# A change to a kernel

A Trainium2 kernel in raw Bass. Each change is traced through the code before it is run; then its result is given, and at the end why.

## The inputs

From the reference program:

~~~python
D_MODEL = 1024
BATCH = 1
SEQ = 256
DEPTH = 1
N_MEM = 256
EPS = 1e-6
NEG = -1e30
A_HEADS = 16
A_HEAD_DIM = 64
A_WIDTH = A_HEADS * A_HEAD_DIM
MOBA_BLOCK = 256
MOBA_TOPK = 3
MOBA_Q_CHUNK = 32
ROPE_THETA = 10000.0
B_HEADS = 8
B_KEY_DIM = 128
B_VAL_DIM = D_MODEL // B_HEADS
B_KEY_WIDTH = B_HEADS * B_KEY_DIM
B_VAL_WIDTH = B_HEADS * B_VAL_DIM
HGRN_CHUNK = 64
X_HEADS = 4
X_HEAD_DIM = D_MODEL // X_HEADS
FFN_HIDDEN = ((8 * D_MODEL + 3 * 256 - 1) // (3 * 256)) * 256
IN_WIDTHS = (A_WIDTH, A_WIDTH, A_WIDTH, B_KEY_WIDTH, B_KEY_WIDTH, B_VAL_WIDTH, B_VAL_WIDTH, D_MODEL, D_MODEL)
IN_WIDTH = A_WIDTH * 3 + B_KEY_WIDTH * 2 + B_VAL_WIDTH * 2 + D_MODEL * 2
DEPTH_2 = 2
CTX_LEN = 256
GRID_W = 64
N_MIXERS = 2
N_LAYERS_A = (DEPTH_2 + 1) // 2
N_LAYERS_B = DEPTH_2 // 2
BRANCH_WIDTH = D_MODEL
DA_HEAD_DIM = 64
DA_HEADS = BRANCH_WIDTH // (2 * DA_HEAD_DIM)
DA_QK_WIDTH = DA_HEADS * 2 * DA_HEAD_DIM
DA_IN_WIDTH = 2 * DA_QK_WIDTH + 2 * BRANCH_WIDTH
def setup_inputs(seed=0):
    out = dict(first_inputs(seed))
    for name, value in second_inputs(seed + 1).items():
        if name != "x":
            out[name + "_2"] = value
    return out
def setup_inputs(seed=0):
    import zlib
    import numpy as np
    out = dict(_drawn_inputs(seed))
    spreads = {}
    factors = {'norm_mix_g': 5.298,
     'hgrn_lb_logits': 2.695,
     'hgrn_norm_g': 7.691,
     'norm_x_g': 8.0,
     'norm_mem_g': 8.0,
     'norm_ffn_g': 3.948,
     'final_norm_g': 2.808,
     'ada_b_2': 2.678,
     'post_g_2': 2.721,
     'a_subln_g_2': 3.35,
     'b_qk_g_2': 8.0}
    for name, (base, spread) in spreads.items():
        noise = np.random.default_rng([zlib.crc32(name.encode()), seed]).standard_normal(out[name].shape)
        drawn = base * np.exp(spread * noise) if base else spread * noise
        out[name] = __import__('jax').numpy.asarray(drawn.astype(out[name].dtype))
    for name, factor in factors.items():
        out[name] = (out[name] * factor).astype(out[name].dtype)
    return out
~~~

## The kernel

This version passes the check below. Parts that the changes do not touch are left out, as marked.

~~~python
import math
from contextlib import ExitStack
import numpy as np
import concourse.bass as bass
from concourse import mybir
F32 = mybir.dt.float32
F32R = mybir.dt.float32r
I32 = mybir.dt.int32
U32 = mybir.dt.uint32
ALU = mybir.AluOpType
ACT = mybir.ActivationFunctionType
AX_X = mybir.AxisListType.X
P = 128
T = 256
D = 1024
DT = D // P
EPS = 1e-6
NEG = -1e30
FFN = 2816
FT = FFN // P
A_HEADS, A_HD = 16, 64
B_HEADS = 8
X_HEADS, X_HD = 4, 256
# ... lines 24 to 29 stand in the diff
PI_B = float(np.float32(int((TWO_PI - PI_A) * 2 ** 20) / 2 ** 20))
PI_C = TWO_PI - PI_A - PI_B
ROUND = 1.5 * 2 ** 23
PI_F = 3.1415925
# ... lines 34 to 40 stand in the diff
NCOLS = _at
RAW, HL, LOOK = 7, 4, 3
NLIN = 3
def program(nc, dram, out_dram):
    ctx = ExitStack()
    with ctx:
# ... lines 47 to 49 left out
        def place(name, shape, dt=F32, offset=None):
            n = int(np.prod(shape[1:])) * 4
            if offset is None:
                offset = at[0]
                at[0] += (n + 31) // 32 * 32
            return nc.alloc_sbuf_tensor_at(name, shape, dt, offset=offset)
        raw = place("w_raw", [P, RAW, DT * P])
# ... lines 57 to 60 left out
        def slab(name, i, shape, dt=F32, extra=0):
            return place(name, [P] + shape, dt, slab0 + i * SLAB + extra)
# ... lines 63 to 73 left out
        causal = place("causal", [P, 2 * P])
        hmask_at = at[0]
        hmask = place("hmask", [P, LEVELS, P], U32)
        tab2 = place("tab2", [P, 4, T], F32, hmask_at)
# ... lines 78 to 84 stand in the diff
        coef = place("coef", [P, 4, 8])
        assert at[0] <= 229368, at[0]
        xT = slab("xT", 0, [DT, T])
        XH, XL = slab("XH", 1, [DT, T], F32R), slab("XL", 2, [DT, T], F32R)
# ... lines 89 to 102 left out
        hres = slab("hres", 3, [DT, T])
        NH, NL = slab("NH", 5, [DT, T], F32R), slab("NL", 6, [DT, T], F32R)
        QX = slab("QX", 7, [DT, T])
        CH, CL = slab("CH", 8, [DT, T], F32R), slab("CL", 9, [DT, T], F32R)
# ... lines 107 to 112 stand in the diff
        ZH, ZL = slab("ZH", 8, [DT, 2 * T], F32R), slab("ZL", 6, [DT, 2 * T], F32R)
        Y2 = slab("Y2", 12, [DT, 2 * T])
        QB = slab("QB", 10, [DT, T])
        KB = slab("KB", 11, [GQ_KV, 2 * T])
# ... lines 117 to 126 left out
        def sem(name):
            return ctx.enter_context(nc.semaphore(name))
# ... lines 129 to 135 stand in the diff
        const_in, x_in, mem_in, x_again, ctx_in, tab_in = (sem(n) for n in
                                                            ("const_in", "x_in", "mem_in", "x_again", "ctx_in", "tab_in"))
        tables = sem("tables")
        tables_act = sem("tables_act")
        tables_pe = sem("tables_pe")
        sq_ready, sq_used = sem("sq_ready"), sem("sq_used")
        ms_ready, rt_ready = sem("ms_ready"), sem("rt_ready")
        diag_ready, bc_ready, rstd_ready = sem("diag_ready"), sem("bc_ready"), sem("rstd_ready")
        op_hi, op_ready = sem("op_hi"), sem("op_ready")
        u_ready = sem("u_ready")
        res_ready = sem("res_ready")
        half_done = sem("half_done")
        gate_in, silu_done = sem("gate_in"), sem("silu_done")
        hg_dec, hg_k = sem("hg_dec"), sem("hg_k")
        rot_ready, roped = sem("rot_ready"), sem("roped")
        scored, maxed, exped, probs_ready = (sem(n) for n in ("scored", "maxed", "exped", "probs_ready"))
        transposed, pt_ready, pv_done, heads_out = (sem(n) for n in ("transposed", "pt_ready", "pv_done", "heads_out"))
        gates_ready = sem("gates_ready")
        hg_qk, hg_scored, hg_taken, hg_att, hg_pv, hg_out = (sem(n) for n in
                                                             ("hg_qk", "hg_scored", "hg_taken", "hg_att", "hg_pv", "hg_out"))
        gate_used = sem("gate_used")
        dve_chain, act_chain = sem("dve_chain"), sem("act_chain")
        stored = sem("stored")
        def col(name, i=0):
            return cols[:, COLS[name][0] + i:COLS[name][0] + i + 1]
        def colr(name):
            a, n = COLS[name]
            return cols[:, a:a + n]
        steps = []
        tiles = []
        n_lin = [0]
        n_split = [0]
        n_ada = [0]
        n_z = [0]
        rot_uses = []
        stage_last = {}
        lin_of = {}
        pending = []
# ... lines 174 to 177 left out
        def lin_step(stage, t, kts, feat, op, width, evac, kind="split", part=None):
            pieces = []
            for tt in ([t] if feat else [t, t + 1]):
                k = 0
# ... lines 182 to 193 stand in the diff
            g = n_lin[0]
            n_lin[0] += 1
            stage_last[stage] = g
            slot = len(rot_uses)
            if evac[0] == "silu":
                rot_uses.append(("lin", g + 1))
                n_gate[0] += 1
            elif evac[0] == "zgate":
                n_z[0] += 1
                rot_uses.append(("z", n_z[0]))
            if part == 0:
                n_half[0] += 1
            pos = n_split[0]
            s = {"g": g, "pieces": pieces, "feat": feat, "op": op, "w": width, "evac": evac, "part": part,
                 "t": t, "stage": stage, "pos": pos, "kind": kind, "kts": kts, "half": n_half[0],
                 "slot": slot, "z": n_z[0], "gate": n_gate[0], "first_slot": None if feat or kind != "split" else (pos - 2) % HL}
            assert feat or (pos % 2 == 0)
            if evac[0] == "qk3":
                s["sq"] = new_sq(evac[3], 0, None, width // P, 1)
                lin_sq[0] = s["sq"]
            s["later"] = defer[0]
            steps.append(("lin", s))
            lin_of[stage, t] = g
            if defer[0]:
                pending.append(s)
        def operand(H, L, wide=False, ops=None):
            return {"H": H, "L": L, "wide": wide, "ops": ops}
# ... lines 221 to 229 left out
        def sq_step(N, k, src, K=DT, after=None, kind="sq"):
# ... lines 231 to 252 left out
        def gain_step(k, src, gain, H, L, after=None):
            n_op[0] += 1
# ... lines 255 to 267 stand in the diff
            return n_res[0]
        lin_sq = [None]
        n_norm, n_sq, n_bc, n_op, n_hi, n_u, n_res, n_gate, n_half = ([0] for _ in range(9))
        units = []
        combos = []
        groups = []
        n_rope = [0]
        def rope_step(dst, halves, cos, sin, after_g=None, after_res=None):
            steps.append(("rope", {"r": n_rope[0], "dst": dst, "half": halves, "cos": cos, "sin": sin,
# ... lines 277 to 286 stand in the diff
                cb["c"] = len(combos)
                combos.append(cb)
                for u in cb["units"]:
# ... lines 290 to 329 left out
        def feat8(stage, op, evac, width=T, kts=DT, fill=None):
# ... lines 331 to 410 left out
        for i in range(2 * ROUNDS):
# ... lines 412 to 415 left out
            if kv:
                n, t, ev, feat = kv.pop(0)
# ... lines 418 to 426 stand in the diff
                hg_norm(i - ROUNDS)
        evac_pending()
        defer[0] = False
# ... lines 430 to 436 stand in the diff
            n_op[0] += 1
# ... lines 438 to 456 stand in the diff
        q_todo = list(range(8))
        def q_x():
            lin_step("q_x", q_todo.pop(0), DT, True, op3, T, ("R", QX, N3))
        q_x()
# ... lines 461 to 466 stand in the diff
                        for s in range(2) for k in range(2)]}
            pv = []
# ... lines 469 to 472 left out
            return {"units": [u], "blocks": [(0, 0), (128, 256), (256, 128), (384, 384)], "out": (0, 128), "pv": pv,
                    "copies": [(slice(0, 512), probsT, slice(0, 512))], "first": True, "last": True,
                    "evac": ("split", [(CH[:, 2 * h + dv, :], CL[:, 2 * h + dv, :], slice(dv * 256, dv * 256 + 256))
                                       for dv in range(2)])}
        def fill_x():
# ... lines 478 to 495 stand in the diff
        rt_step(NP[1])
        ops_c = []
        def ctx_norm():
# ... lines 499 to 505 stand in the diff
            steps.append(("final", {"N": N5, "k": k, "res_n": n_res[0]}))
# ... lines 507 to 510 left out
        ops2 = [n_op[0] - DT + k + 1 for k in range(DT)]
# ... lines 512 to 521 stand in the diff
                lin_step("v_2", t, DT, False, W2, 2 * T, ("tok", V2, t, None), "split", part)
# ... lines 523 to 528 stand in the diff
            for part in range(3):
                us = []
# ... lines 531 to 639 left out
        for part in range(2):
# ... lines 641 to 668 left out
        splits = [t for t in tiles if t["kind"] == "split"]
        assert n_norm[0] <= 40
        done_groups = seen_rt = seen_bc = seen_c = 0
        for kind, s in steps:
# ... lines 673 to 686 left out
        w_out_pos = max(s["pos"] for k, s in steps if k == "lin" and s["stage"] == "w_out")
        def after_lin(eng, g):
            for b in range(NLIN):
                uses = len(range(b, g + 1, NLIN))
# ... lines 691 to 699 stand in the diff
        def source_ready(eng, after, first):
            if after is None:
                eng.wait_ge(x_in, 16)
            elif after == "mem":
                eng.wait_ge(mem_in, 16)
            elif after == "ctx":
                eng.wait_ge(ctx_in, 16)
            elif after[0] == "hg":
                eng.wait_ge(hg_out, after[1])
            elif after[0] == "g":
                after_lin(eng, after[1])
            elif after[0] == "res":
                eng.wait_ge(res_ready, after[1])
            elif after[0] == "heads":
                eng.wait_ge(heads_out, after[1])
# ... lines 715 to 723 left out
        def landed(eng, tile):
            eng.wait_ge(w_landed[tile["i"] % RAW], 16 * (tile["i"] // RAW + 1))
        def rot_free(eng, slot):
            if slot >= 2:
                kind, n = rot_uses[slot - 2]
                if kind == "rope":
                    eng.wait_ge(roped, n)
                elif kind == "z":
                    eng.wait_ge(gate_used, n)
                else:
                    eng.wait_ge(lin_out[n % NLIN], n // NLIN + 1)
        block = ctx.enter_context(nc.Block())
        @block.sync
        def _(sp):
            sp.dma_start(cols[:, :], dram["cols"]).then_inc(cols_in, 16)
            sp.dma_start(xT[:, :, :], dram["xT"]).then_inc(x_in, 16)
            for name, dst in (("positions", rot[:, 0, 0:T].bitcast(I32)), ("ident", ident[:, :]),
                              ("ones", ones[:, :]), ("causal", causal[:, :]), ("hmask", hmask[:, :, :])):
                sp.dma_start(dst, dram[name]).then_inc(const_in, 16)
            def load(tile):
                i = tile["i"]
                if i >= RAW:
                    old = tiles[i - RAW]
                    if old["kind"] == "split":
# ... lines 748 to 754 stand in the diff
            for tile in tiles:
                load(tile)
            sp.wait_ge(res_ready, last_res)
            sp.dma_start(out_dram, X2[:, :, :]).then_inc(stored, 16)
            sp.wait_ge(stored, 16)
        @block.tensor
        def _(pe):
# ... lines 762 to 771 left out
            def products(s):
                g = s["g"]
# ... lines 774 to 788 stand in the diff
                    after_lin(pe, stage_last["br_hgrn"])
                if s["stage"] == "ffn_out":
                    after_lin(pe, stage_last["up"])
                if s["stage"] in ("w_out0", "w_out1"):
                    pe.wait_ge(gate_used, s["z"])
                op, W = s["op"], s["w"]
                H, L, wide = op["H"], op["L"], op["wide"]
# ... lines 796 to 805 left out
                for tile in s["pieces"]:
# ... lines 807 to 811 left out
                    for k in range(tile["n"]):
# ... lines 813 to 815 left out
                        first, final = kk == 0, kk == s["kts"] - 1
# ... lines 817 to 820 left out
                        last = nc.tensor.matmul(bank[:, 0:W], wl, moving(H, kk), start=False, stop=final)
# ... lines 822 to 826 left out
                for tt in tts:
                    o = bank[:, tt % 2 * 2 * P:(tt % 2 + 1) * 2 * P]
                    for k in range(DT):
# ... lines 830 to 834 left out
                        last = nc.tensor.matmul(o, xl, wh, start=False, stop=(k == DT - 1))
                if s["part"] == 0:
                    last.then_inc(half_done, 1)
                else:
                    last.then_inc(w_used, 2)
            def sq(s):
# ... lines 841 to 847 left out
                for tt in range(s["tts"]):
                    last = nc.tensor.matmul(sum_bank[:, 2 * tt:2 * tt + 2], sqr[:, s["m"] % 2, tt * P:(tt + 1) * P],
                                            ones[:, 0:2], start=(s["k"] == 0 and tt == 0),
                                            stop=(s["k"] == s["K"] - 1 and tt == s["tts"] - 1))
                last.then_inc(sq_used, 1)
            def bc(s):
# ... lines 854 to 860 stand in the diff
                    .then_inc(bc_ready, 1)
            def score(u):
# ... lines 863 to 870 left out
                for c0, w, q_, k_, st, sp_ in u["mm"]:
                    last = nc.tensor.matmul(sc_bank[i % 2][:, c0:c0 + w], q_, k_, start=st, stop=sp_)
                last.then_inc(scored, 1)
            def transp(cb):
# ... lines 875 to 878 left out
                src = probs[:, cb["units"][-1]["u"] % 4, :]
                for c0, d0 in cb["blocks"]:
                    last = nc.tensor.transpose(pt_bank[:, d0:d0 + P], src[:, c0:c0 + P], ident[:, :])
                last.then_inc(transposed, 1)
            def values(cb):
# ... lines 884 to 887 left out
                for c0, w, v_, b, st, sp_ in cb["pv"]:
                    moving = probsT[:, cb["c"] % 2, b[0]:b[0] + b[1]] if isinstance(b, tuple) else b
                    last = nc.tensor.matmul(o_bank[r0:r0 + m, c0:c0 + w], v_, moving, start=st, stop=sp_)
                last.then_inc(pv_done, 1)
            def hform(s):
# ... lines 893 to 903 left out
                for h in range(4):
# ... lines 905 to 913 left out
                    else:
                        last = nc.tensor.matmul(b[:, o:o + P], kv_[:, 0:P], qv[:, P:2 * P], start=True, stop=True)
                last.then_inc(hg_scored, 1)
            def hvalues(s):
# ... lines 918 to 920 left out
                for h in range(4):
# ... lines 922 to 927 left out
                    last = nc.tensor.matmul(b[:, o + P:o + 2 * P], v_[1], probs[:, h // 2, o + P:o + 2 * P],
                                            start=False, stop=True)
                    if h % 2:
                        last.then_inc(hg_pv, 1)
# ... lines 932 to 937 left out
        def _(pool):
            nc.gpsimd.memset(mhalf[:, :], -0.5).then_inc(pool_const, 1)
            pool.wait_ge(pool_const, 1)
            for kind, s in steps:
# ... lines 942 to 946 left out
                if kind == "load_mem":
                    pool.wait_ge(sq_ready, DT)
                    pool.wait_ge(op_ready, DT)
                    pool.dma_start(memT[:, :, :], dram["memT"]).then_inc(mem_in, 16)
                if kind == "load_again":
# ... lines 952 to 959 stand in the diff
                    pool.wait_ge(hg_dec, s["grp"] * LEVELS + r - 1)
                    pool.wait_ge(hg_scored, i - 1)
                    half, _f, Bv, _q, kv_, _qd, kd = half_views(i)
                    w = 2 * half if i < 4 else half
                    nc.gpsimd.tensor_tensor(kd[:, :, 0:w], kv_[:, :, 0:w], Bv[:, :, 0:w], ALU.mult).then_inc(hg_k, 1)
        @block.scalar
        def _(act):
            chained = [0]
            split_done = [0]
            scal = nc.scalar
            def chain(ins):
                chained[0] += 1
                ins.then_inc(act_chain, 1)
                act.wait_ge(act_chain, chained[0])
            def split(upto, stream):
                for i in range(split_done[0], min(upto, len(splits))):
# ... lines 976 to 979 left out
                    if i >= HL:
                        act.wait_ge(w_used, i - HL + 1)
                    n = tile["n"] * P
                    scal.copy(w_hi[:, i % HL, 0:n], raw[:, tile["i"] % RAW, 0:n]).then_inc(w_hi_ready, 1)
                    split_done[0] = i + 1
# ... lines 985 to 997 stand in the diff
                    act.wait_ge(sq_used, m - 1)
                dst = sqr[:, m % 2, 0:W]
                if len(src.shape) == 3:
                    dst = dst.rearrange("p (h t) -> p h t", h=src.shape[1])
                scal.activation(dst, src, ACT.Square).then_inc(sq_ready, 1)
# ... lines 1003 to 1005 left out
            def linear(s):
                g, ev, t, W = s["g"], s["evac"], s["t"], s["w"]
                bank = lin[g % NLIN]
                free = lin_out[g % NLIN]
                if ev[0] == "act":
                    lin_done(act, s)
                    scal.copy(ev[1][:, t, 0:W], bank[:, 0:W]).then_inc(free, 1)
                elif ev[0] == "tok":
                    lin_done(act, s)
                    cs = slice(t * P, (t + 2) * P)
                    if ev[3] is None:
                        a = 0 if s["part"] is None else 2 * s["part"]
                        scal.copy(ev[1][:, a:a + 2, cs], bank[:, :].rearrange("p (t n) -> p t n", t=2)).then_inc(free, 1)
                    else:
                        n = ev[3]["n"]
                        act.wait_ge(rt_ready, ev[3]["rti"] + 1)
                        for tt in range(2):
                            ins = scal.activation(ev[1][:, tt, cs], bank[:, tt * 2 * P:(tt + 1) * 2 * P], ACT.Copy,
# ... lines 1024 to 1049 left out
            def shift(s):
                if s["pos"]:
                    act.wait_ge(w_used, s["pos"])
                for k in range(DT):
                    act.wait_ge(u_ready, s["u0"] + k + 1)
                    scal.activation(s["H"][:, s["st"], k, :], probs[:, k % 2, 0:T], ACT.Identity,
                                    bias=ada[:, 24 * s["layer"] + k, s["st"]:s["st"] + 1]).then_inc(op_hi, 1)
            def rope(s):
# ... lines 1058 to 1063 left out
                for p0 in range(0, P, 2 * hf):
                    scal.mul(rot[p0:p0 + hf, r % 2, 0:T], s["dst"][p0 + hf:p0 + 2 * hf, :], -1.0)
                    ins = scal.copy(rot[p0 + hf:p0 + 2 * hf, r % 2, 0:T], s["dst"][p0:p0 + hf, :])
                ins.then_inc(rot_ready, 1)
            def score(u):
# ... lines 1069 to 1072 left out
                for j, (c0, w, mask) in enumerate(u["segs"]):
                    dst = probs[:, i % 4, c0:c0 + w]
                    ins = scal.activation(dst, dst if mask is not None else sc_bank[i % 2][:, c0:c0 + w], ACT.Exp,
                                          bias=stat[:, 0, i % 4, j:j + 1],
                                          scale=u["scale"] if u["rt"] is None else stat[:, 3, i % 4, 0:1],
                                          accum_out=stat[:, 1, i % 4, j:j + 1])
                ins.then_inc(exped, 1)
            def transp(cb):
# ... lines 1081 to 1086 stand in the diff
                        dst = dst[:, cb["c"] % 2, cs]
                    else:
                        src = src.rearrange("p (a n) -> p a n", a=dst.shape[1])
                    scal.copy(dst, src).then_inc(pt_ready, 1)
            def hvalues(s):
                for j in range(2):
                    act.wait_ge(hg_pv, 2 * s["grp"] + j + 1)
                    a = 4 * s["grp"] + 2 * j
# ... lines 1095 to 1101 stand in the diff
                    for tile in s["pieces"]:
                        split(pos + LOOK, tile["i"])
                        pos += tile["kind"] == "split"
# ... lines 1105 to 1110 stand in the diff
        def _(dve):
            chained = [0]
            split_done = [0]
            vec = nc.vector
            def chain(ins):
                chained[0] += 1
                ins.then_inc(dve_chain, 1)
                dve.wait_ge(dve_chain, chained[0])
            def split(upto, stream):
                for i in range(split_done[0], min(upto, len(splits))):
# ... lines 1121 to 1125 left out
                    if i >= HL:
                        dve.wait_ge(w_used, i - HL + 1)
# ... lines 1128 to 1131 left out
            def setup(s):
# ... lines 1133 to 1149 left out
                vec.tensor_tensor(lamt[0:64, 0:2], lp[:, :, 0], lp[:, :, 1], ALU.mult).then_inc(tables, 1)
                l0 = cols[:, COLS["lb"][0]:COLS["lb"][0] + 8]
                l1 = cols[:, COLS["lb"][0] + 8:COLS["lb"][0] + 16]
# ... lines 1153 to 1159 stand in the diff
                chain(vec.tensor_scalar(lbt[:, 3, :], lbt[:, 0, :], -1.0, 1.0, ALU.mult, ALU.add))
                chain(vec.tensor_sub(lamt[:, 4:5], lamt[:, 3:4], lamt[:, 2:3]))
                vec.tensor_scalar(lamt[:, 4:5], lamt[:, 4:5], -LAM_INIT, None, ALU.add).then_inc(tables, 1)
            def two_parts(H, L, src):
# ... lines 1164 to 1171 left out
            def evacuate(s):
                if "bc" in s:
                    bc(s["bc"])
                g, ev, t, W = s["g"], s["evac"], s["t"], s["w"]
                bank = lin[g % NLIN]
                free = lin_out[g % NLIN]
# ... lines 1178 to 1186 stand in the diff
                    vec.tensor_mul(rot[:, s["slot"] % 2, 0:W], bank[:, 0:W], r_of(ev[2], W)).then_inc(free, 1)
                elif ev[0] == "up":
# ... lines 1189 to 1192 left out
                    two_parts(FH[:, t, :], FL[:, t, :], r).then_inc(free, 1)
                elif ev[0] == "zgate":
                    O_, H, L = ev[1:]
# ... lines 1196 to 1198 left out
                    two_parts(H[:, t, :], L[:, t, :], r).then_inc(gate_used, 1)
                elif ev[0] == "gate_a":
                    dve.wait_ge(gates_ready, 5)
                    vec.tensor_mul(ga[:, t, :], ga[:, t, :], bank[:, 0:W]).then_inc(free, 1)
                elif ev[0] == "gate_b":
                    chain(vec.tensor_mul(gb[:, t, :], gb[:, t, :], bank[:, 0:W]))
                    chain(vec.tensor_add(gb[:, t, :], gb[:, t, :], ga[:, t, :]))
                    two_parts(GH[:, t, :], GL[:, t, :], gb[:, t, :]).then_inc(free, 1)
                elif ev[0] == "add":
                    dve.wait_ge(x_again, 16)
                    vec.tensor_add(ev[1][:, t, :], ev[1][:, t, :], bank[:, 0:W]).then_inc(free, 1)
# ... lines 1210 to 1214 left out
            def bc(s):
# ... lines 1216 to 1222 left out
                vec.tensor_tensor(diag[:, 0:w, :], i_, r, ALU.mult).then_inc(diag_ready, 1)
                dve.wait_ge(bc_ready, s["r"] + 1)
                vec.tensor_copy(rstd[:, s["r"] % 2, 0:s["w"]], sum_bank[:, 0:s["w"]]).then_inc(rstd_ready, 1)
            def cosr(s):
                dve.wait_ge(tables_act, 1)
# ... lines 1228 to 1231 left out
            def gain(s):
                dve.wait_ge(op_hi, s["hi"])
                vec.scalar_tensor_tensor(s["L"], s["src"], col(s["gain"], s["k"]), s["H"].bitcast(F32), ALU.mult,
                                         ALU.subtract).then_inc(op_ready, 1)
            def shift(s):
                r = r_of(s["N"], T)
                j0, st = 24 * s["layer"], s["st"]
# ... lines 1239 to 1247 stand in the diff
                    if k < DT:
                        if k >= 2:
                            dve.wait_ge(op_ready, s["op0"] + k - 1)
                        vec.scalar_tensor_tensor(probs[:, k % 2, 0:T], s["src"][:, k, :], coef[:, 0, k:k + 1], r,
                                                 ALU.mult, ALU.mult).then_inc(u_ready, 1)
# ... lines 1253 to 1255 left out
                        vec.scalar_tensor_tensor(s["L"][:, st, j, :], probs[:, j % 2, 0:T], ada[:, j0 + j, st:st + 1],
                                                 s["H"][:, st, j, :].bitcast(F32), ALU.add, ALU.subtract)\
                            .then_inc(op_ready, 1)
            def post(s):
                k, st = s["k"], s["st"]
                r = r_of(s["N"], s["N"]["w"])[:, st * T:(st + 1) * T]
                if k == 0:
                    after_lin(dve, stage_last["w_out1" if s["layer"] else "w_out0"])
                    j0 = 24 * s["layer"]
                    if s["res_n"] > 1:
                        dve.wait_ge(res_ready, s["res_n"] - 1)
                    dve.wait_ge(transposed, s["combos"])
                    chain(vec.tensor_mul(coef[:, 1, :], ada[:, j0 + 16:j0 + 24, st], colr(f"post{s['layer']}")))
# ... lines 1269 to 1271 left out
            def final(s):
# ... lines 1273 to 1275 left out
                vec.scalar_tensor_tensor(X2[:, k, :], hres[:, k, :], col("final", k), r_of(s["N"], T), ALU.mult,
                                         ALU.mult).then_inc(res_ready, 1)
# ... lines 1278 to 1403 left out
            def htake(s):
# ... lines 1405 to 1415 left out
                for j in range(2):
                    if r <= LEVELS:
                        m = hmask[:, r - 1:r, :] if r else ident[:, :].bitcast(U32).rearrange("p (a n) -> p a n", a=1)
                        m = m.broadcast_to([P, 4, P])
                        ins = vec.copy_predicated(probs[:, j, :].rearrange("p (a n) -> p a n", n=P), m,
                                                  banks[j][:, :].rearrange("p (a n) -> p a n", n=P))
                    else:
                        ins = vec.tensor_copy(probs[:, 2, 2 * j * P:(2 * j + 2) * P].rearrange("p (a n) -> p a n", n=P),
                                              banks[j][:, :].rearrange("p (a n) -> p a n", n=2 * P)[:, :, 0:P])
                ins.then_inc(hg_taken, 1)
# ... lines 1426 to 1428 left out
            pos = stream = 0
            for kind, s in steps:
                if kind == "lin":
                    for tile in s["pieces"]:
                        split(pos + LOOK, tile["i"])
                        pos += tile["kind"] == "split"
# ... lines 1435 to 1440 stand in the diff
    k, n = w.shape
    return np.ascontiguousarray(w.reshape(k // P, P, n // P, P).transpose(2, 1, 0, 3).reshape(n // P, P, k))
def feature_major(x):
    return np.ascontiguousarray(x.T.reshape(DT, P, -1).transpose(1, 0, 2))
# ... lines 1445 to 1465 left out
def kernel(**inputs):
# ... lines 1467 to 1470 left out
    vec = np.zeros((P, NCOLS), np.float32)
    def put(name, rows):
        at, n = COLS[name]
        vec[:rows.shape[1], at:at + n] = rows.T
# ... lines 1475 to 1481 stand in the diff
    put("invfreq", const.pop("invfreq").reshape(1, P))
    arrays = dict(const)
    arrays["cols"] = vec
# ... lines 1485 to 1494 left out
    cut(a["w_in"][0], ("q_a", "k_a", "v_a", "q_b", "f_b", "i_b", "og_b", "g_a", "g_b"), [D] * 9)
    cut(a["wkv_x"][0], ("k_x", "v_x"), [D] * 2)
    cut(a["w_ffn_in"][0], ("gate", "up"), [FFN] * 2)
# ... lines 1498 to 1504 stand in the diff
    out = nc.dram_tensor("out", (P, DT, T), F32, kind="ExternalOutput").ap()
    program(nc, dram, out)
    r = run_bass_kernel_spmd(nc, [{f"in_{n}": v for n, v in arrays.items()}], core_ids=[0])
    got = r.results[0]["out"]
    return np.ascontiguousarray(got.transpose(1, 0, 2).reshape(D, T).T).reshape(1, T, D)
~~~

## The check

Each version is built for the chip and then run in the instruction-level simulator with its race detector on. The run must end, and the outputs must be finite and agree with the reference within bounds. A version can fail by a data race, a semaphore race, a deadlock, NaN or inf, wrong values, a read of memory that it has not written, or a refusal by the build. The simulator fills memory that was never written with NaN and refuses most reads of bytes that still belong to an earlier tile.

## Change 1, to the kernel above

~~~diff
--- before.py
+++ after.py
@@ -24,6 +24,7 @@
 DA_HEADS, DA_HD = 8, 64
 GQ_HEADS, GQ_KV, GQ_HD = 8, 2, 128
 LAM_INIT = 0.8 - 0.6 * math.exp(-0.3 * 0)
+ADA_TILES = 48
 LEVELS = 7
 TWO_PI = 2 * math.pi
 PI_A = 6.28125
@@ -34,7 +35,7 @@
 COLS = {}
 _at = 0
 for _name, _n in [("norm_mix", 8), ("hgrn", 8), ("norm_x", 8), ("norm_mem", 8), ("norm_ffn", 8),
-                  ("final", 8), ("pre0", 8), ("pre1", 8), ("post0", 8), ("post1", 8), ("c", 8), ("c_ctx", 8),
+                  ("final", 8), ("pre0", 8), ("pre1", 8), ("post0", 8), ("post1", 8),
                   ("ada_b", 48), ("subln", 1), ("qk_g", 2), ("lb", 16), ("lam", 4), ("invfreq", 1)]:
     COLS[_name] = (_at, _n)
     _at += _n
@@ -78,7 +79,6 @@
         cs1 = place("cs1", [P, 2, T])
         cols = place("cols", [P, NCOLS])
         ada = place("ada", [P, 48, 2])
-        silu_c = place("silu_c", [P, DT, 2])
         stat = place("stat", [P, 4, 4, 2])
         lbt = place("lbt", [P, 4, 8])
         lamt = place("lamt", [P, 6])
@@ -107,6 +107,8 @@
         FH, FL = slab("FH", 7, [FT, T], F32R), slab("FL", 10, [FT, T], F32R)
         X2, XC = slab("X2", 0, [DT, T]), slab("XC", 1, [DT, T])
         WH, WL = slab("WH", 12, [2, DT, T], F32R), slab("WL", 3, [2, DT, T], F32R)
+        silu_c = slab("silu_c", 2, [2, D])
+        prods = [slab("prod0", 4, [2, D]), slab("prod1", 5, [2, D])]
         wideT = [slab("wideT0", 2, [4, 512]), slab("wideT1", 5, [4, 512])]
         Q2, K2 = slab("Q2", 10, [DT, 2 * T]), slab("K2", 8, [DT, 2 * T])
         V2 = slab("V2", 6, [4, D])
@@ -129,7 +131,8 @@
         w_landed = [sem(f"w_landed{i}") for i in range(RAW)]
         w_hi_ready, w_lo_ready = sem("w_hi_ready"), sem("w_lo_ready")
         w_used = sem("w_used")
-        ada_used = sem("ada_used")
+        c_in, c_ready = sem("c_in"), sem("c_ready")
+        ada_mul, ada_sum = sem("ada_mul"), sem("ada_sum")
         lin_out = [sem(f"lin_out{i}") for i in range(NLIN)]
         cols_in = sem("cols_in")
         pool_const = sem("pool_const")
@@ -182,12 +185,8 @@
                 while k < kts and part != 1:
                     n = min(DT, kts - k)
                     tile = {"stage": stage, "t": tt, "k": k, "n": n, "kind": kind, "i": len(tiles)}
-                    if kind == "split":
-                        tile["s"] = n_split[0]
-                        n_split[0] += 1
-                    else:
-                        tile["a"] = n_ada[0]
-                        n_ada[0] += 1
+                    tile["s"] = n_split[0]
+                    n_split[0] += 1
                     tiles.append(tile)
                     pieces.append(tile)
                     k += n
@@ -255,13 +254,15 @@
             n_hi[0] += 1
             steps.append(("gain", {"k": k, "src": src, "gain": gain, "H": H, "L": L, "after": after, "op": n_op[0],
                                    "hi": n_hi[0], "pos": n_split[0]}))
+        biased = []
         def shift_step(N, layer, st, src, H, L):
             first = n_op[0]
             n_op[0] += DT
             n_hi[0] += DT
-            steps.append(("shift", {"N": N, "layer": layer, "st": st, "src": src, "H": H, "L": L, "op0": first,
+            steps.append(("shift", {"bias": layer not in biased, "ada_sums": 2 * ada_first[-1], "N": N, "layer": layer, "st": st, "src": src, "H": H, "L": L, "op0": first,
                                     "hi0": n_hi[0] - DT, "u0": n_u[0], "pos": n_split[0]}))
             n_u[0] += DT
+            biased.append(layer)
         def post_step(N, layer, st, y, res, k):
             n_res[0] += 1
             steps.append(("post", {"N": N, "layer": layer, "st": st, "y": y, "res": res, "k": k, "res_n": n_res[0]}))
@@ -277,10 +278,21 @@
                                    "after_g": after_g, "after_res": after_res, "slot": len(rot_uses)}))
             n_rope[0] += 1
             rot_uses.append(("rope", n_rope[0]))
+        ada_tiles = []
         def ada_some(k):
             for _ in range(k):
-                if n_ada[0] < 48:
-                    lin_step("ada", n_ada[0], DT, True, None, 2, "ada", "ada")
+                n = len(ada_tiles)
+                if n < ADA_TILES:
+                    tile = {"stage": "ada", "t": n, "k": 0, "n": DT, "kind": "ada", "i": len(tiles), "a": n,
+                            "prod": prods[ada_slab[0]], "first": n in ada_first, "pos": n_split[0]}
+                    if n:
+                        steps.append(("adasum", ada_tiles[-1]))
+                    tiles.append(tile)
+                    ada_tiles.append(tile)
+                    steps.append(("adamul", tile))
+                    if n == ADA_TILES - 1:
+                        steps.append(("adasum", tile))
+        ada_slab, ada_first = [0], [0]
         def attention(new_units, fill):
             todo = []
             for cb in new_units:
@@ -418,9 +430,6 @@
                 lin_step(n, t, DT, feat, MW, T, ev)
                 if n == "k_x" and t == 0:
                     bc_with(NM)
-                ada_some(1)
-            else:
-                ada_some(2)
             if i % ROUNDS == ROUNDS - 1:
                 steps.append(("hvalues", {"grp": i // ROUNDS}))
             if i in (ROUNDS, ROUNDS + 1):
@@ -430,7 +439,6 @@
         steps.append(("load_again", {}))
         hg_norm(2)
         hg_norm(3)
-        ada_some(6)
         ops = []
         for pr, N in enumerate(hg_norms):
             bc_step(N)
@@ -438,19 +446,19 @@
             steps.append(("hgate", {"N": N, "pr": pr}))
             ops += [n_op[0]] * 2
         feat8("br_hgrn", operand(HH, HLo, ops=ops), ("gate_b", None))
-        def residual(stage, op, kts, gain, H, L, beside=None):
+        def residual(stage, op, kts, gain, H, L, beside=None, ada_each=0):
             N = new_norm(D, T)
             ops = []
             for t in range(8):
                 lin_step(stage, t, kts, True, op, T, ("add", hres))
                 if t == 0 and beside:
                     beside()
+                ada_some(ada_each)
                 sq_step(N, t, hres[:, t, :], DT, ("g", lin_of[stage, t]), "late")
                 if gain:
                     gain_step(t, hres[:, t, :], gain, H[:, t, :], L[:, t, :], ("g", n_lin[0] - 1))
                     ops.append(n_op[0])
             rt_step(N)
-            ada_some(3 if gain else 0)
             return N, operand(H, L, ops=ops) if gain else None
         N3, op3 = residual("w_out", operand(GH, GL), DT, "norm_x", NH, NL)
         steps.append(("load_ctx", {}))
@@ -461,6 +469,7 @@
         bc_with(N3)
         for _ in range(3):
             q_x()
+        steps.append(("silu_c", {}))
         def head_x(h):
             u = {"segs": [(0, 256, None), (256, 256, None)], "scale": X_HD ** -0.5, "rt": None, "need_q": 2 * h + 1,
                  "mm": [(s * 256, 256, QX[:, 2 * h + k, s * 128:s * 128 + 128], KX[:, 2 * h + k, :], k == 0, k == 1)
@@ -478,18 +487,17 @@
             if q_todo:
                 q_x()
                 q_x()
-                ada_some(1)
-            else:
-                ada_some(5)
+            ada_some(2)
         attention([head_x(h) for h in range(X_HEADS)], fill_x)
-        N4, op4 = residual("wo_x", operand(CH, CL), DT, "norm_ffn", NH, NL)
+        N4, op4 = residual("wo_x", operand(CH, CL), DT, "norm_ffn", NH, NL, ada_each=1)
         for t in range(FT):
             lin_step("gate", t, DT, True, op4, T, ("silu", None, N4))
             if t == 0:
                 bc_with(N4)
             lin_step("up", t, DT, True, op4, T, ("up", None, N4))
-        ada_some(48)
-        g_ada = stage_last["ada"]
+            ada_some(t % 2)
+        ada_slab[0] = 1
+        ada_first.append(len(ada_tiles))
         NP = [new_norm(D, T), new_norm(D, T)]
         for k in range(DT):
             sq_step(NP[1], k, XC[:, k, :], DT, "ctx")
@@ -499,7 +507,7 @@
             bc_step(NP[1])
             shift_step(NP[1], 0, 1, XC, WH, WL)
             ops_c.extend(n_op[0] - DT + k + 1 for k in range(DT))
-        N5, _ = residual("ffn_out", operand(FH, FL), FT, None, None, None, ctx_norm)
+        N5, _ = residual("ffn_out", operand(FH, FL), FT, None, None, None, ctx_norm, 1)
         bc_step(N5)
         for k in range(DT):
             n_res[0] += 1
@@ -512,10 +520,12 @@
         W2 = operand(WH, WL, True, ops2)
         for t in range(8):
             lin_step("q_2", t, DT, True, W2, 2 * T, ("act", Q2))
+            ada_some(1)
             if t:
                 rope_step(Q2[:, t - 1, 0:T], 32, tab2[:, 0, :], tab2[:, 1, :], n_lin[0] - 2)
         for t in range(8):
             lin_step("k_2", t, DT, True, W2, 2 * T, ("act", K2))
+            ada_some(1)
             rope_step(K2[:, t - 1, 0:T] if t else Q2[:, 7, 0:T], 32, tab2[:, 0, :], tab2[:, 1, :], n_lin[0] - 2)
         for t in range(0, 8, 2):
             for part in range(2):
@@ -523,6 +533,8 @@
             if t == 0:
                 rope_step(K2[:, 7, 0:T], 32, tab2[:, 0, :], tab2[:, 1, :], n_lin[0] - 3)
         roped_2 = n_rope[0]
+        ada_some(ADA_TILES)
+        combo_da = len(combos)
         def head_da(h):
             made = []
             vh = [V2[:, i, h * 128:h * 128 + 128] for i in range(4)]
@@ -691,9 +703,7 @@
                 if uses:
                     eng.wait_ge(lin_out[b], uses)
         def lin_done(eng, s):
-            if s["kind"] == "ada":
-                eng.wait_ge(ada_used, s["pieces"][0]["a"] + 1)
-            elif s["part"] == 0:
+            if s["part"] == 0:
                 eng.wait_ge(half_done, s["half"])
             else:
                 eng.wait_ge(w_used, s["pos"])
@@ -748,7 +758,7 @@
                         sp.wait_ge(w_hi_ready, old["s"] + 1)
                         sp.wait_ge(w_lo_ready, old["s"] + 1)
                     else:
-                        sp.wait_ge(ada_used, old["a"] + 1)
+                        sp.wait_ge(ada_mul, 2 * old["a"] + 2)
                 n = tile["n"] * P
                 sp.dma_start(raw[:, i % RAW, 0:n], dram[tile["stage"]][tile["t"], :, tile["k"] * P:tile["k"] * P + n])\
                     .then_inc(w_landed[i % RAW], 16)
@@ -774,15 +784,6 @@
                 bank = lin[g % NLIN]
                 if g >= NLIN:
                     pe.wait_ge(lin_out[g % NLIN], g // NLIN)
-                if s["kind"] == "ada":
-                    tile = s["pieces"][0]
-                    landed(pe, tile)
-                    pe.wait_ge(tables_act, 2)
-                    for k in range(DT):
-                        last = nc.tensor.matmul(bank[:, 0:2], raw[:, tile["i"] % RAW, k * P:(k + 1) * P],
-                                                silu_c[:, k, :], start=(k == 0), stop=(k == DT - 1))
-                    last.then_inc(ada_used, 1)
-                    return
                 if s["stage"] in ("br_attn", "wo_x"):
                     pe.wait_ge(heads_out, s["groups"])
                 if s["stage"] == "w_out":
@@ -854,7 +855,7 @@
                 pe.wait_ge(diag_ready, s["r"] + 1)
                 pe.wait_ge(ms_ready, s["n_rt"])
                 if s["r"] == 0:
-                    pe.wait_ge(tables_act, 3)
+                    pe.wait_ge(tables_act, 2)
                 if s["n_bc"]:
                     pe.wait_ge(rstd_ready, s["n_bc"])
                 nc.tensor.matmul(sum_bank[:, 0:s["w"]], ones[:, :], diag[:, 0:s["tts"], :], start=True, stop=True)\
@@ -952,8 +953,20 @@
                     pool.wait_ge(hg_out, 4)
                     pool.dma_start(hres[:, :, :], dram["xT"]).then_inc(x_again, 16)
                     pool.dma_start(tab2[:, :, :], dram["tab2"]).then_inc(tab_in, 16)
+                if kind == "adamul":
+                    a = s["a"]
+                    landed(pool, s)
+                    pool.wait_ge(c_ready, 1)
+                    if s["first"]:
+                        pool.wait_ge(w_used, s["pos"])
+                    for st in range(2):
+                        if a:
+                            pool.wait_ge(ada_sum, 2 * a - 1 + st)
+                        nc.gpsimd.tensor_tensor(s["prod"][:, st, :], raw[:, s["i"] % RAW, :], silu_c[:, st, :],
+                                                ALU.mult).then_inc(ada_mul, 1)
                 if kind == "load_ctx":
                     pool.wait_ge(w_used, w_out_pos)
+                    pool.dma_start(silu_c[:, :, :], dram["c_rows"]).then_inc(c_in, 16)
                     pool.dma_start(XC[:, :, :], dram["ctxT"]).then_inc(ctx_in, 16)
                 if kind == "hform" and s["r"] >= 2:
                     i, r = s["i"], s["r"]
@@ -985,13 +998,18 @@
             def setup(s):
                 act.wait_ge(tables, 1)
                 scal.activation(cs1[:, :, :], cs1[:, :, :], ACT.Sin).then_inc(tables_act, 1)
-                for j, name in enumerate(("c", "c_ctx")):
-                    ins = scal.activation(silu_c[:, :, j], colr(name), ACT.Silu)
-                ins.then_inc(tables_act, 1)
                 act.wait_ge(tables_pe, 1)
                 scal.activation(lamt[:, 2:4], sum_bank[:, 0:2], ACT.Exp).then_inc(tables_act, 1)
                 act.wait_ge(tables, 4)
                 scal.activation(lbt[:, 1:3, :], lbt[:, 1:3, :], ACT.Exp).then_inc(tables_act, 1)
+            def silu_c_(s):
+                act.wait_ge(c_in, 16)
+                scal.activation(silu_c[:, :, :], silu_c[:, :, :], ACT.Silu).then_inc(c_ready, 1)
+            def adasum(s):
+                for st in range(2):
+                    act.wait_ge(ada_mul, 2 * s["a"] + st + 1)
+                    pr = s["prod"][:, st, :]
+                    scal.activation(pr, pr, ACT.Copy, accum_out=ada[:, s["a"], st:st + 1]).then_inc(ada_sum, 1)
             def square(s, src, W):
                 m = s["m"]
                 if m >= 2:
@@ -1081,6 +1099,9 @@
                 act.wait_ge(transposed, cb["c"] + 1)
                 if cb["pvo"] >= 2:
                     act.wait_ge(pv_done, cb["pvo"] - 1)
+                if cb["c"] == combo_da:
+                    act.wait_ge(ada_mul, 2 * ADA_TILES)
+                    act.wait_ge(ada_sum, 2 * ADA_TILES)
                 for src, dst, cs in cb["copies"]:
                     src = pt_bank[:, src]
                     if cs is not None:
@@ -1095,7 +1116,8 @@
                     scal.copy(qb[:, a:a + 2, :], sc_bank[j][:, :].rearrange("p (h t) -> p h t", h=2))\
                         .then_inc(hg_out, 1)
             do = {"setup": setup, "lin": linear, "sq": sq, "sqa": sq, "gain": gain, "shift": shift, "score_exp": score,
-                  "transp": transp, "rope": rope, "gates": gates_, "hvalues": hvalues}
+                  "transp": transp, "rope": rope, "gates": gates_, "hvalues": hvalues,
+                  "silu_c": silu_c_, "adasum": adasum}
             pos = stream = 0
             for kind, s in steps:
                 if kind == "lin":
@@ -1105,6 +1127,8 @@
                         stream = tile["i"] + 1
                 else:
                     split(pos + LOOK, stream)
+                    if kind == "adamul":
+                        stream = s["i"] + 1
                 if kind in do:
                     do[kind](s)
         @block.vector
@@ -1153,7 +1177,7 @@
                 chain(vec.tensor_tensor(lbt[:, 0, :], l0, l1, ALU.max))
                 vec.tensor_sub(lbt[:, 1, :], l0, lbt[:, 0, :]).then_inc(tables, 1)
                 vec.tensor_sub(lbt[:, 2, :], l1, lbt[:, 0, :]).then_inc(tables, 1)
-                dve.wait_ge(tables_act, 4)
+                dve.wait_ge(tables_act, 3)
                 chain(vec.tensor_add(lbt[:, 0, :], lbt[:, 1, :], lbt[:, 2, :]))
                 chain(vec.reciprocal(lbt[:, 0, :], lbt[:, 0, :]))
                 chain(vec.tensor_mul(lbt[:, 0, :], lbt[:, 0, :], lbt[:, 1, :]))
@@ -1178,9 +1202,7 @@
                 if ev[0] in ("act", "tok", "qk3"):
                     return
                 lin_done(dve, s)
-                if ev == "ada":
-                    vec.tensor_scalar(ada[:, t, :], bank[:, 0:2], col("ada_b", t), None, ALU.add).then_inc(free, 1)
-                elif ev[0] == "R":
+                if ev[0] == "R":
                     vec.tensor_mul(ev[1][:, t, :], bank[:, 0:W], r_of(ev[2], W)).then_inc(free, 1)
                 elif ev[0] == "silu":
                     rot_free(dve, s["slot"])
@@ -1239,9 +1261,13 @@
                 if s["pos"]:
                     dve.wait_ge(w_used, s["pos"])
                 dve.wait_ge(transposed, s["combos"])
-                after_lin(dve, g_ada)
                 if s["op0"]:
                     dve.wait_ge(op_ready, s["op0"])
+                if s["bias"]:
+                    dve.wait_ge(ada_sum, 2 * (j0 + 24))
+                    b_ = colr("ada_b")[:, j0:j0 + 24].unsqueeze(2).broadcast_to([P, 24, 2])
+                    chain(vec.tensor_tensor(ada[:, j0:j0 + 24, :], ada[:, j0:j0 + 24, :], b_, ALU.add))
+                    dve.wait_ge(ada_sum, s["ada_sums"])
                 chain(vec.tensor_scalar(coef[:, 0, :], ada[:, j0 + 8:j0 + 16, st], 1.0, None, ALU.add))
                 chain(vec.tensor_mul(coef[:, 0, :], coef[:, 0, :], colr(f"pre{s['layer']}")))
                 for k in range(DT + 1):
@@ -1435,6 +1461,8 @@
                         stream = tile["i"] + 1
                 else:
                     split(pos + LOOK, stream)
+                    if kind == "adamul":
+                        stream = s["i"] + 1
                 if kind in do:
                     do[kind](s)
 def tiled(w):
@@ -1475,7 +1503,7 @@
     for name, v in (("norm_mix", a["norm_mix_g"]), ("hgrn", a["hgrn_norm_g"]), ("norm_x", a["norm_x_g"]),
                     ("norm_mem", a["norm_mem_g"]), ("norm_ffn", a["norm_ffn_g"]), ("final", a["final_norm_g"]),
                     ("pre0", a["pre_g_2"][0]), ("pre1", a["pre_g_2"][1]), ("post0", a["post_g_2"][0]),
-                    ("post1", a["post_g_2"][1]), ("c", a["c_2"]), ("c_ctx", a["c_ctx_2"]), ("ada_b", a["ada_b_2"]),
+                    ("post1", a["post_g_2"][1]), ("ada_b", a["ada_b_2"]),
                     ("subln", a["a_subln_g_2"]), ("qk_g", a["b_qk_g_2"]), ("lb", a["hgrn_lb_logits"])):
         put(name, v.reshape(-1, P))
     put("lam", a["a_lambda_2"].reshape(4, DA_HD))
@@ -1498,7 +1526,9 @@
     cut(a["a_w_in_2"][0], ("q_2", "k_2", "v_2", "z_2"), [D] * 4)
     cut(a["b_w_in_2"][0], ("q_3", "k_3", "v_3", "z_3"), [D, GQ_KV * GQ_HD, GQ_KV * GQ_HD, D])
     arrays.update({n: tiled(w) for n, w in stages.items()})
-    arrays["ada"] = np.concatenate([tiled(a["ada_w_2"][i]) for i in range(2)])
+    arrays["ada"] = np.ascontiguousarray(a["ada_w_2"].transpose(0, 2, 1)).reshape(ADA_TILES, P, D)
+    c_rows = np.stack([a["c_2"].reshape(D), a["c_ctx_2"].reshape(D)])
+    arrays["c_rows"] = np.ascontiguousarray(np.broadcast_to(c_rows, (P, 2, D)))
     nc = bacc.Bacc("TRN2", target_bir_lowering=False, num_devices=1)
     dram = {n: nc.dram_tensor(f"in_{n}", v.shape, mybir.dt.from_np(v.dtype), kind="ExternalInput").ap()
             for n, v in arrays.items()}
~~~

### Trace

1. The hunks in order.
- Constants: `ADA_TILES = 48`. `COLS` loses `c` and `c_ctx` (16 columns).
- Placement: the old `silu_c` [P, DT, 2] goes. `silu_c` [2, D] is now slab 2, and `prods` are slabs 4 and 5, each [2, D].
- Semaphores: `ada_used` becomes `c_in`, `c_ready`, `ada_mul`, `ada_sum`.
- `lin_step`: only split tiles remain. `shift_step` gains `bias` and `ada_sums`.
- `ada_some` now emits `adasum`/`adamul` steps, and its calls move to `fill_x`, `residual`, the gate/up loop, `q_2`, `k_2` and a final flush.
- `lin_done`, the SP reuse wait and the PE `ada` branch change. `tables_act` counts drop by one.
- Pool gets `adamul` and the `c_rows` load. ACT gets `silu_c_`, `adasum` and a wait at `combo_da`. DVE drops the ada evacuation and adds the bias in `shift`.
- Host: `ada` is laid out as [48, P, D], and `c_rows` is [P, 2, D].

2. Space and shapes. `silu_c` and each prod take 2*1024*4 = 8192 bytes per partition. A [DT, T] slab view is 8*256*4 = 8192 bytes, so each fits where such a tensor fits. The separate `silu_c` and 16 columns leave, so `at[0]` shrinks. Is the multiply legal? `raw[:, slot, :]` is [P, 1024], `silu_c[:, st, :]` is [P, 1024], both in SBUF. Pool touches no PSUM there. This closes.

3. The mathematics. Tile n holds row p = output n*128+p over its 1024 inputs. The product with the broadcast row, summed along the free dimension by `accum_out=ada[:, s["a"], st:st + 1]`, gives the required scalar. The layout `transpose(0, 2, 1)).reshape(ADA_TILES, P, D)` gives layer 0 tiles 0 to 23 and layer 1 tiles 24 to 47. That agrees with `j0 = 24 * s["layer"]`. It closes.

4. `tables_act`. The ACT setup now increments it three times: Sin, Exp of `lamt`, Exp of `lbt`. PE waits 2 and DVE waits 3. Old counts were 4, with one removed Silu before the two Exps. Both waits match.

5. `silu_c` data. Pool issues the DMA after `w_used >= w_out_pos`, ACT waits `c_in` 16 and increments `c_ready`, and Pool waits `c_ready` 1. The printed slab-2 names are `XL` and `wideT0`. Could `wideT0` overwrite it early? The added ACT wait at `cb["c"] == combo_da` for `ada_mul` and `ada_sum` of 96 guards that. Other slab-2 occupants of lines 89 to 102 are left out.

6. Product handshake. For tile 0, Pool waits `c_ready` and `w_used`, writes st 0 (`ada_mul` 1) and st 1 (2). ACT waits 1, sums, waits 2, sums, so `ada_sum` reaches 2. For tile 1, Pool waits `ada_sum` 2*1-1+0 = 1, then 2, which are exactly the reads of each half. For tile 47 it waits 93 and 94. The final increments give 96 and 96. SP's `2 * old["a"] + 2` is the completion of both products. All counts agree.

7. Order of steps. Creating tile n appends `("adasum", ada_tiles[-1])` for tile n-1 and then `("adamul", tile)`. Thus the sum of the newest tile is not in the list until a further tile is created, or unless n is 47. Does anything wait for that newest sum before then?

8. The candidate is `shift`. After the gate/up loop, `ada_first.append(len(ada_tiles))` stores K, the number of tiles so far. `residual("wo_x", ..., ada_each=1)` gives 8, and `ada_some(t % 2)` for t = 0 to 21 gives 11. `fill_x` gives 2 per call; the calls per attention are in left-out lines. With four calls, for example, K = 8+8+11 = 27. What follows does not depend on the exact figure, provided K is below 48. At two tiles per call, 48 would need about 15 fill calls for four heads, and the second slab and later `ada_some` calls would be idle.

9. Between the append and the next tile, the steps are:
- `sq_step` for each k, `rt_step(NP[1])`;
- `residual("ffn_out", ..., ctx_norm, 1)`, trip t = 0: `lin_step("ffn_out", 0, ...)`, then `beside()`, then `ada_some(ada_each)`.

`beside` is `ctx_norm`, whose body is `bc_step(NP[1])`, `shift_step(NP[1], 0, 1, XC, WH, WL)`, `ops_c.extend(...)`. So the `shift` step stands before the `adasum` of tile K-1, which only the following `ada_some(1)` appends.

10. The value waited for. `shift_step` runs after the append, so `2 * ada_first[-1]` = 2K, 54 in the example. It is the first shift of layer 0, so `bias` is true. DVE waits `ada_sum` 48 (satisfied by tiles 0 to 23), adds the bias, then executes `dve.wait_ge(ada_sum, s["ada_sums"])` with 2K. The sums ahead of `shift` in ACT's program are tiles 0 to K-2, giving 2(K-1) = 52.

11. Can ACT get past its own `shift` to reach the missing sum? ACT runs `for kind, s in steps` in order, and `shift` is in its `do`. There it executes `act.wait_ge(u_ready, s["u0"] + k + 1)`, with u0 = 0 here and k = 0, so it needs 1. The only printed increment of `u_ready` is DVE's `scalar_tensor_tensor(probs[:, k % 2, 0:T], ...)`, which follows the blocked `ada_sum` wait. ACT therefore waits for DVE at `u_ready` 1, and DVE waits for ACT at `ada_sum` 2K. `ada_sum` has no other incrementer than `adasum`. This is a cycle on every schedule.

12. Does anything reorder the steps? Lines 673 to 686 are left out, but each engine loop iterates `steps` as built. Pool's next `adamul` would not help, since only ACT increments `ada_sum`.

13. Why the wait exists: `WL` is slabs 3 and 4, so the st=1 half of WL overlaps `prod0` in slab 4. DVE must not write it before the last slab-4 sum. The purpose is sound, but the sum concerned is queued behind the shift.

14. Remaining places.
- `prod1` on slab 5 shares with `NH`; tile K waits `w_used` for `s["pos"]`, which includes all gate and up tiles, so those reads are finished.
- The split look-ahead is given `stream = s["i"] + 1` at `adamul`. The guard using it is left out. A tile's `adamul` depends only on the previous sum, already earlier in the list.
- Occupants of slab 4 at the first `adamul` lie in left-out lines; the `w_used` wait covers PE reads of earlier weight products. This is open, as is slab 2, but only possible.

15. Forecast. The slab-4 and slab-2 overlaps remain unproved. The `shift` cycle is certain from the printed lines: ACT at `u_ready`, DVE at `ada_sum` 2K with at most 2K-2 reachable. The run is expected to stop in the context shift beside `ffn_out`.

Verdict before the run: it deadlocks (chance of passing: 5 in 100).

### Result

The version deadlocked.

~~~text
DeadlockException: Deadlock detected!
simulate(): machine quiescent with 31 timeline(s) still parked — deadlock:
  core 0 I-10545: parked on SemWait { wait: SyncWait { sync_type: semaphore, id: 113, ant_name: Some("ada_sum"), wait_mode: sem_ge_imm, wait_value: Some(53), wait_reg: None }, receive_overhead_ns: 35 }
  core 0 I-12123: parked on SemWait { wait: SyncWait { sync_type: semaphore, id: 137, ant_name: Some("u_ready"), wait_mode: sem_ge_imm, wait_value: Some(1), wait_reg: None }, receive_overhead_ns: 8 }
[cut]
~~~

## Trying a fix

Step 11 found this cycle. `u_ready` 1 is ACT's wait in the shift. `ada_sum` 53 is Pool's `2 * a - 1 + st` for tile 27, so K is 27; DVE's wait for 54 is presumably in the cut. Tile 26's `adasum` must precede the shift, and tile 27 must not repeat it.

~~~diff
--- before.py
+++ after.py
@@ -286,5 +286,5 @@
                     tile = {"stage": "ada", "t": n, "k": 0, "n": DT, "kind": "ada", "i": len(tiles), "a": n,
                             "prod": prods[ada_slab[0]], "first": n in ada_first, "pos": n_split[0]}
-                    if n:
+                    if n not in ada_first:
                         steps.append(("adasum", ada_tiles[-1]))
                     tiles.append(tile)
@@ -499,4 +499,5 @@
         ada_slab[0] = 1
         ada_first.append(len(ada_tiles))
+        steps.append(("adasum", ada_tiles[-1]))
         NP = [new_norm(D, T), new_norm(D, T)]
         for k in range(DT):
~~~

Tile 26's sum now stands before the shift, so ACT brings `ada_sum` to 54 before it waits for `u_ready`. Tiles 0 and 27 add no earlier sum, so each tile is summed once and the total stays 96. ACT now waits for tile 26's products sooner, but Pool needs only earlier sums and a loaded tile for them. The main risk is an overlap in slabs 2, 4 or 5 with a left-out tensor, which the deadlock may have hidden. Chance of passing: 77 in 100.

The patched version passed the check.

The run bears out the cause and that the sum hoisted ahead of the shift ends the deadlock; the patched version was not run on a chip. The patch cures the fault and keeps every wait. It also moves a wait: ACT now waits for tile 26's products before the squares of `XC`. Emitting the sum in `ctx_norm`, just before `shift_step`, would place that wait later in ACT's order. "Pool needs only earlier sums and a loaded tile" omits `c_ready`, already met by then.

## Why change 1 failed

A wait can be met only if no increment it needs stands behind a step that itself needs what the waiting engine does after that wait. The rule rests on the code: the ACT and DVE blocks each run `for kind, s in steps` in order. Before the change, every ada `lin_step` held its matmuls, and `after_lin(dve, g_ada)` looked back only at steps already in the list. The cycle of semaphore waits would hang a chip too (not run).

The trace in hindsight. Steps 7 to 11 decided it; they hold, and the failing run stopped in the cycle they name.

Step 4 is false in "one removed Silu": the loop made two Silu activations with one increment. Its "Old counts were 4" holds for the total of increments and for DVE's wait; the PE wait in `bc` was 3. The conclusion that both new waits match stands.

Step 12 is too wide in "each engine loop iterates `steps` as built": SP runs `for tile in tiles`, and the PE loop is not printed. ACT and DVE, which form the cycle, do iterate `steps`. Step 14 is too narrow in "depends only on the previous sum": `adamul` also waits for `landed`, for `c_ready` and, on the first tile of each slab, for `w_used`.

Step 8 took four `fill_x` calls as an example; the failing run confirms its total. Steps 5 and 14 left the occupants of slabs 2 and 4 open because of left-out lines. The patched version keeps those placements and passed the check, so the simulator found no fault there.

To carry over. When a software-pipelined emitter appends an item's last step only on the next item's turn, list the steps before that turn and check that none waits for that last step on the engine that must run it, or on one whose work after that wait this engine needs before that turn. Flush the pending step before such a wait is placed.
